# A change to a kernel

A Trainium2 kernel in raw Bass. Each change is traced through the code before it is run; then its result is given, and at the end why.

## The inputs

From the reference program:

~~~python
D_MODEL = 1024
BATCH = 1
SEQ = 512
DEPTH = 1
N_GROUPS = 4
GROUP_WIDTH = D_MODEL // N_GROUPS
HEAD_DIM = 64
GROUP_HEADS = GROUP_WIDTH // HEAD_DIM
CONV_CH = GROUP_WIDTH
CONV_WIDTH = 3
NSA_HEADS = GROUP_HEADS
CMP_LEN = 32
CMP_STRIDE = 16
SLC_LEN = 64
N_SLC = 16
WINDOW = 512
CMP_HIDDEN = GROUP_WIDTH
MLA_HEADS = GROUP_HEADS
Q_LORA = 3 * GROUP_WIDTH // 4
KV_LORA = GROUP_WIDTH // 2
NOPE_DIM = HEAD_DIM
ROPE_DIM = HEAD_DIM // 2
V_DIM = HEAD_DIM
ROPE_THETA = 10000.0
SB_HEADS = GROUP_HEADS
N_BUCKETS = 32
MAX_DISTANCE = 128
D_FF = 4 * D_MODEL
Q_BLOCK = 128
EPS = 1e-6
A_SIZES = [CONV_CH] * 3
NSA_SIZES = [NSA_HEADS * HEAD_DIM] + [HEAD_DIM] * 6 + [3 * NSA_HEADS]
MLA_SIZES = [Q_LORA, KV_LORA, ROPE_DIM]
SB_SIZES = [SB_HEADS * HEAD_DIM] * 3
IN_SIZES = A_SIZES + NSA_SIZES + MLA_SIZES + SB_SIZES
IN_COLS = sum(IN_SIZES)
f32 = jnp.float32
DEPTH_2 = 2
N_MIXERS = 2
CONV_WIDTH_2 = 31
HGRN_HEADS = 8
HGRN_DK = D_MODEL // HGRN_HEADS
CHUNK = 64
def setup_inputs(seed=0):
    out = dict(first_inputs(seed))
    for name, value in second_inputs(seed + 1).items():
        if name != "x":
            out[name + "_2"] = value
    return out
def setup_inputs(seed=0):
    import zlib
    import numpy as np
    out = dict(_drawn_inputs(seed))
    spreads = {}
    factors = {'conv_b': 6.911,
     'nsa_q_norm': 8.0,
     'nsa_k_norm': 8.0,
     'mla_q_a_norm': 7.399,
     'mla_kv_norm': 5.377,
     'mla_q_norm': 8.0,
     'mla_k_norm': 7.435,
     'out_norm_w': 3.776,
     'norm2_w': 3.689,
     'norm1_g_2': 6.578,
     'norm2_g_2': 9.257,
     'ada_b_2': 4.506,
     'conv_dw_b_2': 64.0,
     'conv_ln_g_2': 64.0,
     'conv_ln_b_2': 200.0,
     'hgrn_lb_logits_2': 8.0,
     'hgrn_gn_g_2': 26.929}
    for name, (base, spread) in spreads.items():
        noise = np.random.default_rng([zlib.crc32(name.encode()), seed]).standard_normal(out[name].shape)
        drawn = base * np.exp(spread * noise) if base else spread * noise
        out[name] = __import__('jax').numpy.asarray(drawn.astype(out[name].dtype))
    for name, factor in factors.items():
        out[name] = (out[name] * factor).astype(out[name].dtype)
    return out
~~~

## The kernel

This version passes the check below. Parts that the changes do not touch are left out, as marked.

~~~python
import math
from contextlib import ExitStack
import numpy as np
import concourse.bass as bass
from concourse import mybir
F32 = mybir.dt.float32
F32R = mybir.dt.float32r
I32 = mybir.dt.int32
BF16 = mybir.dt.bfloat16
ALU = mybir.AluOpType
ACT = mybir.ActivationFunctionType
AXX = mybir.AxisListType.X
S = 512
D = 1024
KC = 8
# ... lines 16 to 80 left out
def wide(v, *dims):
    return bass.AP(v.tensor, v.offset, [list(v.ap[0])] + [list(d) for d in dims])
class Engine:
# ... lines 84 to 86 left out
    def wait_ge(self, sem, value):
        if value > self.met.get(id(sem), 0):
            self.e.wait_ge(sem, value)
            self.met[id(sem)] = value
    def did(self, ins):
        ins.then_inc(self.own, 1)
        self.n += 1
        return self.n
    def settle(self):
        self.wait_ge(self.own, self.n)
# ... lines 97 to 101 left out
    def act(self, out, in_, func, **kw):
        self.load_table(func)
        return self.e.activation(out, in_, func, **kw)
class Names:
    pass
class Banks:
# ... lines 108 to 112 left out
        self.mm = 0
    def claim(self, key, b, readers=1, told=True):
        assert key not in self.of
        before = self.emptied[b]
        self.used[b] += told
        self.emptied[b] += readers
        self.of[key] = (b, self.used[b], self.emptied[b])
        return b, before
# ... lines 121 to 123 left out
    def bank(self, key):
        return self.of[key][0]
    def full(self, key):
        b, n, _ = self.of[key]
        return self.full_[b], n
    def evac(self, key):
        b, _, n = self.of[key]
        return self.evac_[b], n
# ... lines 132 to 208 left out
def hgrn_steps():
# ... lines 210 to 213 left out
    def merged(h, more):
        turns, steps, held = project(h, 3) + project(h + 1, 0, 1, 2), [], [("g", h, 2)]
        for step, n in zip([None] + scores(h) + [("ns", h)], (4, 1, 4, 3, 3, 3, 3, 3, 3, 2, 2, 1, 0)):
            steps.append(([step] if step else []) + held)
            held = []
            for _ in range(n):
                steps.append(turns.pop(0))
                _, g, w, q = steps[-1][0]
# ... lines 222 to 231 left out
    last = [[x] for x in scores(7)]
    gate = [x for t in project(7, 3) for x in t]
# ... lines 234 to 255 left out
def allocate(nc, ctx, a):
    P = Program()
    P.nc, P.a = nc, a
    def sb(name, shape, dt=F32, where=ctx):
        return where.enter_context(nc.sbuf_tensor(name, shape, dt))
    def sem(name):
        return ctx.enter_context(nc.semaphore(name))
    P.PS = [ctx.enter_context(nc.psum_tensor(f"ps{i}", [128, 512], F32)) for i in range(8)]
    P.own = {n: sem("own_" + n) for n in ("pe", "act", "dve", "sp")}
    Z = P.Z = Names()
    Z.full, Z.evac = [sem(f"full{b}") for b in range(8)], [sem(f"evac{b}") for b in range(8)]
    P.banks = Banks(Z.full, Z.evac)
    Z.x, Z.con, Z.mla, Z.nsin, Z.oh, Z.sc, Z.sc2, Z.mask = (sem(n) for n in (
        "x_in", "con_in", "mla_in", "ns_in", "oh_in", "scr_out", "scr_in", "mask_in"))
    Z.cond_in = [sem(f"cond_in{i}") for i in range(2)]
    Z.ring = [sem(f"ring{i}") for i in range(NRAW)]
    Z.out = sem("stored")
    Z.whi, Z.wlo, Z.ada, Z.mod, Z.cw1, Z.cond = (sem(n) for n in (
        "w_hi", "w_lo", "ada_col", "mod", "cw1_used", "cond"))
    Z.sq, Z.acc, Z.rs, Z.xn, Z.hh, Z.hl = (sem(n) for n in ("sq", "acc", "rs", "xn", "hh", "hl"))
    Z.sqr, Z.fh, Z.fl = (sem(n) for n in ("hid", "hid_hi", "hid_lo"))
    (Z.kr, Z.sqm, Z.bsum, Z.inv, Z.lat, Z.rot, Z.qr, Z.rq, Z.sb, Z.kk, Z.t8, Z.zeros, Z.bl, Z.pa, Z.pd, Z.lg, Z.hs,
# ... lines 278 to 285 stand in the diff
    Z.xo, Z.eps = sem("x_out"), sem("eps")
    P.xT = sb("xT", [128, KC, S])
    P.hh = sb("hh", [128, KC, S], F32R)
    P.hl = sb("hl", [128, KC, S], F32R)
    P.raw = [sb(f"raw{i}", [128, KC, QC]) for i in range(NRAW)]
    P.WH = [sb(f"wh{i}", [128, KC, QC], F32R) for i in range(NSPLIT)]
    P.WL = [sb(f"wl{i}", [128, KC, QC], F32R) for i in range(NSPLIT)]
    P.vec = sb("vec", [128, NVEC])
    P.con = sb("con", [128, 384])
    P.epst = sb("epst", [128, 1])
    P.mod = sb("mod", [128, 96])
    P.ag = sb("ag", [128, 32])
    P.R = sb("R", [128, S])
    P.ident, P.ones, P.bd = P.con[:, 0:128], P.con[:, 128:256], P.con[:, 256:384]
    P.sq = [sb(f"nrm_sq{i}", [128, S]) for i in range(2)]
    P.acc = sb("nrm_acc", [128, S])
    M = P.M = Names()
    with ExitStack() as ph:
# ... lines 304 to 307 left out
        M.P = [sb(f"mP{i}", [128, S], where=ph) for i in range(2)] + [P.acc]
        M.PT = [sb(f"mPT{i}", [128, S], where=ph) for i in range(2)]
        M.st1 = sb("mst", [128, 16], where=ph)
        M.tA, M.tB = P.sq
# ... lines 312 to 339 left out
        M.C = [Xf[:, 0:S + 1], Xf[:, S + 1:2 * S + 2]]
# ... lines 341 to 357 left out
    P.scr = nc.dram_tensor("scr", [4, 640], F32).ap()
    P.F = {}
    for name in ("ffn", "m0", "m1"):
        with ExitStack() as ph:
            F = P.F[name] = Names()
            F.Hh = sb(name + "Hh", [128, 12, S], F32R, ph)
            F.Hl = sb(name + "Hl", [128, 12, S], F32R, ph)
            F.r = [sb(f"{name}r{i}", [128, S], where=ph) for i in range(2)]
            F.rs = [sb(f"{name}rs{i}", [128, S], where=ph) for i in range(2)]
            if name != "m1":
                F.cb = sb(name + "cond", [128, 1024], where=ph)
                F.junk = sb(name + "junk", [128, 1024], BF16, ph)
# ... lines 370 to 383 stand in the diff
        H.msk = sb("hmsk", [128, 7, 128], I32, ph)
        H.W = [sb(f"hW{i}", [128, 4, S], where=ph) for i in range(2)]
        H.WB = sb("hWB", [128, 2, S], where=ph)
        H.F = [sb(f"hF{i}", [128, 2, S], where=ph) for i in range(2)]
        H.T = sb("hT", [128, 2, S], where=ph)
        H.qs = [sb(f"hq{i}", [128, S], where=ph) for i in range(2)]
        H.sg = [sb(f"hs{i}", [128, S], where=ph) for i in range(2)]
# ... lines 391 to 393 left out
        H.ph = sb("hph", [128, 3, S], F32R, ph)
# ... lines 395 to 397 left out
    P.slabs = slab_list()
    P.index = {s: n for n, s in enumerate(P.slabs)}
    P.split_order = [n for n, s in enumerate(P.slabs) if s[0] in SPLIT_KINDS]
    P.split_pos = {n: p for p, n in enumerate(P.split_order)}
    P.spent = {}
    P.early = {name: P.split_pos[P.index[slab]] + 1 for name, slab in FIRST.items()}
    P.cw1_spent = {}
    return P
def V(P, name, i=0, n=1, p=128):
    o = VOFF[name] + i
    return P.vec[0:p, o:o + n]
# ... lines 409 to 414 left out
def pieces(P, p, part=None):
# ... lines 416 to 420 left out
def diag(x):
    return wide(x[:, 0:1, 0:128], [S + 128, 4], [1, 128])
K1, Q1, K2, Q2 = range(4)
def by_side(w, left, right):
    return wide(w[:, left, 0:1], [512 * (right - left) + 1, 2], [2, 256])
def even_odd(x):
    return x.rearrange("p (n two) -> p two n", two=2)
def outer(x, B):
    return wide(x[:, 0:1], *runs(B, 3))
def inner(x, B):
    return wide(x[:, B:B + 1], *runs(B, 1))
def runs(B, step):
# ... lines 433 to 439 stand in the diff
    Z, PS = P.Z, P.PS
    p = P.split_pos[P.index[slab]]
    xh = xh or (lambda k: P.hh[:, k, :])
    xl = xl or (lambda k: P.hl[:, k, :])
    b, before = P.banks.claim_mm(key) if bank is None else P.banks.claim(key, bank)
    wh, wl = P.WH[p % NSPLIT], P.WL[p % NSPLIT]
    c = slice(128 * m, 128 * m + M)
    out = PS[b][0:M, :]
    pe.wait_ge(Z.evac[b], before)
# ... lines 449 to 462 left out
def pe_whole(*args, **kw):
    for _ in pe_project(*args, **kw):
        pass
def pe_pair(a, b):
    for _ in zip(a, b):
        pass
def pe_row_sum(pe, P, name):
    Z, n = P.Z, NU[name] + 1
    b, before = P.banks.claim_mm(("row", name))
    pe.wait_ge(Z.evac[b], before)
    pe.wait_ge(Z.acc, 6 * n)
    pe.e.matmul(P.PS[b][:, :], P.ones, P.acc[:, :], start=True, stop=False)
    pe.wait_ge(Z.sq, 8 * n)
    pe.e.matmul(P.PS[b][:, :], P.ones, P.sq[1][:, :], start=False, stop=True).then_inc(Z.full[b], 1)
    if name in FIRST:
        b, before = P.banks.claim(("idle", name), 7, readers=0, told=False)
        pe.wait_ge(Z.evac[b], before)
        for _ in range(6):
            pe.e.matmul(P.PS[b][:, 0:384], P.ones, P.con[:, :], start=True, stop=True)
def normed(P, name):
    return lambda k: [(P.Z.hl, HL[name] + k + 1)]
# ... lines 484 to 490 left out
    Z, F, f = P.Z, P.F[name], 32 * ("ffn", "m0", "m1").index(name)
# ... lines 492 to 501 left out
def pe_mix(pe, P):
    Z, M, PS, banks = P.Z, P.M, P.PS, P.banks
    mm, tr = pe.e.matmul, pe.e.transpose
    ident, ones = P.ident, P.ones
    live = {}
    def take(key, b, readers=1, told=True):
        _, before = banks.claim(key, b, readers=readers, told=told)
        pe.wait_ge(Z.evac[b], before)
        return PS[b], b
    def take_mm(key):
        b, before = banks.claim_mm(key)
        pe.wait_ge(Z.evac[b], before)
# ... lines 514 to 517 left out
    for step in MIX_STEPS:
# ... lines 519 to 525 left out
        elif kind == "lsum":
            o, _ = take("cq", 6, told=False)
            x = squares("cq0")
            mm(o[:, :], ones, x[:, :], start=True, stop=False).then_inc(Z.bsum, 1)
            x = squares("cq1")
            mm(o[:, :], ones[0:64, :], x[0:64, :], start=False, stop=True).then_inc(Z.bsum, 1)
            o, _ = take("kv", 7, told=False)
            x = squares("kv")
            mm(o[:, :], ones, x[:, :], start=True, stop=True).then_inc(Z.bsum, 1)
# ... lines 535 to 555 left out
        elif kind == "nsum":
            u = "n" + str(step[1])
            o, _ = take(u, 5 + step[1], told=False)
            x = squares(u)
            mm(o[:, :], P.bd, x[:, :], start=True, stop=True).then_inc(Z.bsum, 1)
        elif kind == "ksum":
            u = "k" + str(step[1])
            o, _ = take(u, 2 + step[1], told=False)
# ... lines 564 to 616 left out
        elif kind == "av":
            J = JOBS[step[1]]
            o, _ = take(step, 6)
# ... lines 620 to 649 left out
        elif kind == "cmpt":
            x = step[1]
            o, _ = take(step, 7)
# ... lines 653 to 668 left out
        elif kind == "kcs":
            o, _ = take("kcsum", 7, told=False)
            x = squares("kc")
            mm(o[0:64, 0:31], ones[0:64, 0:64], x[0:64, 0:31], start=True, stop=True).then_inc(Z.bsum, 1)
# ... lines 673 to 698 left out
        elif kind == "yasum":
            o, b = take("ya", 5)
            pe.wait_ge(Z.yasq, 2)
            mm(o[:, :], ones, M.va, start=True, stop=False)
            mm(o[:, :], ones, M.vb[:, 0:S], start=False, stop=True).then_inc(Z.full[b], 1)
# ... lines 704 to 718 left out
    for c in range(8):
        pe_whole(pe, P, ("wout", c), ("woutb", 0), c % 2, lambda t: out_ready(P, 2 + t % 2),
                 lambda t: P.hh[:, 2 + t % 2, :], lambda t: P.hl[:, 2 + t % 2, :], order=(c // 2 * 2, c // 2 * 2 + 1))
def out_ready(P, k):
    return [(P.Z.hl, HL["wout"] + k + 1)] if k < 2 else [P.banks.evac(("gt", k))]
def weights_made(P, J):
    if not J.soft:
        return P.Z.pd, J.k - 15
    return P.Z.pa, J.k + 1 if J.k < 16 else J.k - 15
# ... lines 728 to 761 stand in the diff
    mm = pe.e.matmul
    live = {}
    lvl = 0
    def level_bank(h):
        nonlocal lvl
        lvl += 1
        return 2 + (lvl - 1) % (3 if h < 7 else 2)
    for step in HGRN_STEPS:
        kind = step[0]
        if kind == "h":
            h, w, q = step[1:]
            c = 4 * h + w
            if q == 0:
                live[c] = pe_project(pe, P, ("h", h, w), ("hin", 4 + c // 2), c % 2, normed(P, "hgrn"), parts=8)
            next(live[c])
        elif kind == "v":
# ... lines 778 to 780 left out
            if half == 0:
                for j in range(4):
                    _, before = banks.claim(("v", x, j), 2 + j)
                    pe.wait_ge(Z.evac[2 + j], before)
# ... lines 785 to 800 left out
        elif kind == "diag":
            h = step[1]
            b, before = banks.claim(step, level_bank(h))
            pe.wait_ge(Z.evac[b], before)
# ... lines 805 to 809 left out
        elif kind == "lv":
            h, l = step[1:]
            w = level_arrays(H, h, l)
            b, before = banks.claim(step, level_bank(h))
            pe.wait_ge(Z.evac[b], before)
# ... lines 815 to 821 left out
        elif kind == "x128":
            h, w = step[1], level_arrays(H, step[1], 7)
            b, before = banks.claim(step, level_bank(h))
            pe.wait_ge(Z.evac[b], before)
# ... lines 826 to 830 left out
        elif kind == "x256":
            h, w = step[1], level_arrays(H, step[1], 8)
            for d in range(2):
                b, before = banks.claim(("x256", h, d), 6 - d)
                q0 = 256 * (1 - d)
                pe.wait_ge(Z.evac[b], before)
# ... lines 837 to 843 left out
        elif kind == "pv":
            h = step[1]
            _, before = banks.claim(step, 5)
            pe.wait_ge(Z.evac[5], before)
# ... lines 848 to 854 left out
        elif kind == "y7":
            _, before = banks.claim("y7", 6)
            pe.wait_ge(Z.evac[6], before)
            pe.wait_ge(Z.os, 8)
            mm(PS[6][:, :], P.ones, H.tmp[:, :], start=True, stop=True).then_inc(Z.full[6], 1)
        elif kind == "ns":
            h, g = step[1], step[1] % 4
            if g == 0:
                _, before = banks.claim(("ns", h // 4), 7, told=False)
                pe.wait_ge(Z.evac[7], before)
            pe.wait_ge(Z.os, h + 1)
            mm(PS[7][32 * g:32 * g + 32, :], P.ones[:, 0:32], H.tmp[:, :], start=True, stop=True).then_inc(Z.ns, 1)
        elif kind == "sc":
            h, g = step[1], step[1] % 4
            _, before = banks.claim(step, 6)
            pe.wait_ge(Z.evac[6], before)
            pe.wait_ge(Z.rs, RS["sc0" if h < 4 else "sc4"])
            mm(PS[6][:, :], across(P.ident, g, 128), P.R[32 * g:32 * g + 32, :], start=True,
               stop=True).then_inc(Z.full[6], 1)
        elif kind == "ho":
# ... lines 875 to 877 left out
            if h == 0:
                b, before = banks.claim(("hout", c), (0, 1, 4, 7, 2, 3)[c])
# ... lines 880 to 899 left out
    P.spent[p] = banks.full(("hout", 5))
# ... lines 901 to 919 left out
def act_split(act, P, p, part=None):
    if p >= len(P.split_order):
        return
    Z, n = P.Z, P.split_order[p]
# ... lines 924 to 928 left out
def act_slab(act, P, slab, part=None):
# ... lines 930 to 932 left out
def act_copy(act, P, key, dst, part=slice(0, 128), cols=slice(0, 512)):
# ... lines 934 to 936 left out
def act_rsqrt(act, P, b, p, n, cols=slice(0, 512)):
# ... lines 938 to 940 left out
    act.act(r, r, ACT.Exp, scale=-0.5).then_inc(P.Z.rs, 1)
def act_square_x(act, P, name, c, ready):
    Z, n = P.Z, NU[name]
    act.wait_ge(*ready)
    if c == 0:
        if n:
            act.wait_ge(*P.banks.full(("row", NAMES[n - 1])))
        dst = P.acc
    else:
        dst = P.sq[c % 2]
# ... lines 951 to 955 left out
    key = ("row", name)
    act.wait_ge(*P.banks.full(key))
    act_rsqrt_of(act, P, key, 128, 1024)
def act_rsqrt_of(act, P, key, p, n, cols=slice(0, 512)):
    P.ln_evac = P.banks.evac(key)[1]
    act_rsqrt(act, P, P.banks.bank(key), p, n, cols)
def act_norm(act, P, name, shift=None):
    Z = P.Z
# ... lines 964 to 981 left out
    Z, F, f = P.Z, P.F[name], 32 * ("ffn", "m0", "m1").index(name)
# ... lines 983 to 1011 left out
        act.did(act.act(o, o, ACT.Ln, scale=1.0 / n, bias=P.epst[0:p, :]))
# ... lines 1013 to 1015 left out
        act.act(o, o, ACT.Exp, scale=-0.5).then_inc(P.Z.inv, 1)
def act_mix(act, P):
    Z, M, PS, banks = P.Z, P.M, P.PS, P.banks
# ... lines 1019 to 1024 left out
    for step in MIX_STEPS:
# ... lines 1026 to 1140 left out
        elif kind == "qk":
# ... lines 1142 to 1146 left out
            if J.soft:
                scale = -1.0
                if J.kind == "mla":
                    act.wait_ge(Z.sb, J.k + 1)
                    scale = M.rq[:, 1, 4 * J.h + J.i:4 * J.h + J.i + 1]
# ... lines 1152 to 1154 left out
            else:
# ... lines 1156 to 1161 left out
                act.act(M.L[J.s][:, 0:J.n], PS[b][:, 0:J.n], ACT.Sigmoid, scale=-0.125).then_inc(Z.evac[b], 1)
# ... lines 1163 to 1173 left out
        elif kind == "hd":
            act.wait_ge(*banks.full(("cmpt", step[1])))
            act.act(M.hd[:, step[1], :, 0:31], PS[7][:, 0:64].rearrange("p (a b) -> p a b", a=2)[:, :, 0:31],
                    ACT.Copy).then_inc(Z.evac[7], 1)
        elif kind == "kcq":
# ... lines 1179 to 1181 left out
            act.act(M.kcT[0:64, 0:31], PS[b][0:64, 0:31], ACT.Copy).then_inc(Z.evac[b], 1)
            act.wait_ge(Z.zeros, 1)
# ... lines 1184 to 1188 left out
        elif kind == "yasq":
            act.wait_ge(*banks.evac(("w", 20)))
            for j, sq in enumerate((M.va, M.vb[:, 0:S])):
                act.act(sq, M.ya[j][:, :], ACT.Square).then_inc(Z.yasq, 1)
        elif kind == "gsq":
# ... lines 1194 to 1196 left out
            else:
                act.wait_ge(*banks.evac(("co", i)))
                act.wait_ge(Z.gate, 1)
# ... lines 1200 to 1202 left out
        elif kind == "brs":
# ... lines 1204 to 1212 left out
            act.act(kc, kc, ACT.Exp, scale=-0.5).then_inc(Z.inv, 1)
            act.act(ya, ya, ACT.Exp, scale=-0.5).then_inc(Z.inv, 1)
            act.act(M.sc[:, 2, 4:12], M.sc[:, 1, 4:12], ACT.Exp, scale=-0.5).then_inc(Z.gr, 1)
        elif kind == "bre":
            act.wait_ge(*banks.full(("w", 14)))
            for j, ready in enumerate(((Z.yan, 1), banks.evac("ya"))):
                act.wait_ge(*ready)
                act.act(P.hh[:, j, :], M.ya[j][:, :], ACT.Copy).then_inc(Z.hh, 1)
        elif kind == "kct":
            act.wait_ge(*banks.evac("kcsum"))
            act.act(M.kcT[64:128, 0:31], M.kcT[0:64, 0:31], ACT.Copy).then_inc(Z.kc, 1)
        elif kind == "cexp":
            act.wait_ge(Z.cl, 1)
            act.act(M.Pc, M.Lc, ACT.Exp, scale=0.125).then_inc(Z.ce, 1)
        elif kind == "cTe":
            act_copy(act, P, "cT", M.PcT)
        elif kind == "grs":
            act.settle()
            act.did(act.act(M.sc[:, 1, 0:4], M.sc[:, 0, 0:4], ACT.Ln, scale=1.0 / 256, bias=P.epst[:, :]))
            act.settle()
            act.act(M.sc[:, 2, 0:4], M.sc[:, 1, 0:4], ACT.Exp, scale=-0.5).then_inc(Z.gr, 1)
            act.load_table(ACT.Ln)
        elif kind == "gte":
            c = step[1]
            act.wait_ge(*banks.full(("gt", c)))
            act.act(P.hh[:, c, :], PS[banks.bank(("gt", c))][:, :], ACT.Copy, scale=V(P, "on", c)).then_inc(Z.hh, 1)
# ... lines 1239 to 1244 left out
        act_square_x(act, P, "ffn", c, P.banks.evac(("wout", c)))
def act_conv(act, P):
    Z, C, PS, banks = P.Z, P.C, P.PS, P.banks
    def gate(j):
        act_slab(act, P, ("cin", j))
        i, b = j % 2, banks.bank(("cb", j))
        act.wait_ge(*banks.full(("cb", j)))
        if j >= 2:
# ... lines 1253 to 1269 stand in the diff
            act.wait_ge(Z.hl, HL["cout"] + j - 1)
        g, b = V(P, "lng", j), V(P, "lnb", j)
        act.act(C.pr[j % 2][:, :], C.y[:, j, :], ACT.Silu, scale=g, bias=b).then_inc(Z.ys, 1)
        act.act(P.hh[:, j, :], C.y[:, j, :], ACT.Silu, scale=g, bias=b).then_inc(Z.hh, 1)
    act.load_table(ACT.Ln)
    act_out(act, P, "cout", "m0")
def act_swap(act, P, h, l):
    Z, H, B = P.Z, P.H, 2 ** l
# ... lines 1278 to 1284 left out
    dst, src = level_arrays(H, h, l + 1)[:, 0:2, :], H.W[h % 2][:, K2:Q2 + 1, :]
    run = [[S, 2], [4 * B, 128 // B], [1, 2 * B]]
    act.act(wide(dst[:, 0, B:B + 1], *run), wide(src[:, 0, B:B + 1], *run), ACT.Copy).then_inc(Z.sw, 1)
def act_hgrn(act, P):
    Z, H, PS, banks = P.Z, P.H, P.PS, P.banks
    act.wait_ge(Z.lbd, 1)
    act.act(H.lb[:, :], H.lb[:, :], ACT.Sigmoid).then_inc(Z.lb, 1)
    for step in HGRN_STEPS:
        kind = step[0]
        if kind == "h":
# ... lines 1295 to 1307 left out
            elif w in (1, 2):
                act.act(H.F[i][:, w - 1, :], PS[b][:, :], ACT.Sigmoid).then_inc(Z.f, 1)
                k = by_side(H.W[i], K1, K2) if w == 1 else by_side(H.W[i], K2, K1)
                act.act(k, even_odd(PS[b][:, :]), ACT.Sigmoid,
                        scale=-1.0).then_inc(Z.evac[b], 1)
            else:
                if h >= 2:
                    act.wait_ge(*banks.evac(("pv", h - 2)))
                act.act(H.sg[i][:, :], PS[b][:, :], ACT.Sigmoid).then_inc(Z.gsig, 1)
        elif kind == "v":
            x, half = step[1:]
            act_slab(act, P, ("hin", 2 * x + half))
            if half:
                for j in range(4):
                    act.wait_ge(*banks.full(("v", x, j)))
                    act.act(H.y[:, 4 * x:4 * x + 4, 128 * j:128 * j + 128],
                            PS[2 + j][:, :].rearrange("p (h d) -> p h d", h=4), ACT.Copy).then_inc(Z.evac[2 + j], 1)
        elif kind == "diag":
# ... lines 1326 to 1330 left out
            act.act(diag(H.AT), PS[b][:, :].rearrange("p (j t) -> p j t", j=4), ACT.Copy).then_inc(Z.evac[b], 1)
        elif kind == "lv":
            act_swap(act, P, *step[1:])
        elif kind == "x128":
# ... lines 1335 to 1337 left out
            act.act(wide(H.AT[:, 0, 128:129], [2 * S + 256, 2], [S - 128, 2], [1, 128]),
                    PS[b][:, :].rearrange("p (a x t) -> p a x t", a=2, x=2), ACT.Copy).then_inc(Z.evac[b], 1)
        elif kind == "x256":
            for d in range(2):
# ... lines 1342 to 1344 left out
                act.act(H.AT[:, 2 * d:2 * d + 2, q0:q0 + 256], PS[b][:, :].rearrange("p (x t) -> p x t", x=2),
                        ACT.Copy).then_inc(Z.evac[b], 1)
        elif kind == "pv":
# ... lines 1348 to 1351 left out
            act.act(H.tmp[:, :], PS[5][:, :], ACT.Square).then_inc(Z.os, 1)
# ... lines 1353 to 1368 left out
        elif kind == "part":
# ... lines 1370 to 1374 left out
            act.act(head_parts(P, h)[0], H.y[:, h, :], ACT.Copy).then_inc(Z.hh, 1)
# ... lines 1376 to 1383 left out
    Z = P.Z
# ... lines 1385 to 1406 left out
def dve_split(dve, P, p, part=None):
    if p >= len(P.split_order):
        return
    Z, n = P.Z, P.split_order[p]
# ... lines 1411 to 1416 left out
def dve_slab(dve, P, slab, part=None):
# ... lines 1418 to 1421 left out
    Z, n = P.Z, NU[name]
# ... lines 1423 to 1426 left out
def dve_norm(dve, P, name, gain, shift=None):
    Z, n = P.Z, NU[name]
# ... lines 1429 to 1456 left out
def dve_out(dve, P, name, after, gate=None):
# ... lines 1458 to 1462 left out
def dve_ffn(dve, P, name, after, gate=None):
    Z, F, f = P.Z, P.F[name], 32 * ("ffn", "m0", "m1").index(name)
# ... lines 1465 to 1509 left out
def dve_mix(dve, P):
    Z, M, PS, banks = P.Z, P.M, P.PS, P.banks
    tt, ts, stt = dve.e.tensor_tensor, dve.e.tensor_scalar, dve.e.scalar_tensor_tensor
# ... lines 1513 to 1516 left out
    for step in MIX_STEPS:
# ... lines 1518 to 1575 left out
        elif kind == "qk":
# ... lines 1577 to 1583 left out
            if J.soft:
# ... lines 1585 to 1588 left out
                if J.kind == "mla":
                    dve.settle()
                    bias, scale = M.mc[:, 512 - n:512], 96 ** -0.5
                else:
                    dve.wait_ge(Z.t8, 1)
                    bias, scale = M.T8[:, J.h, 512 - n:512], 0.125
# ... lines 1595 to 1617 left out
        elif kind == "av":
# ... lines 1619 to 1621 left out
            rs, sm = M.st1[:, 8 + J.u:9 + J.u], M.st1[:, 4 + J.u:5 + J.u]
# ... lines 1623 to 1644 left out
        elif kind == "zeros":
# ... lines 1646 to 1650 left out
            dve.e.memset(M.vb[:, 0:2], 0.0).then_inc(Z.zeros, 1)
        elif kind == "bl":
# ... lines 1653 to 1655 left out
            tt(M.bl[x], src, wide(V(P, "pos", 16 * x, 16), [1, 16], [0, 31]), ALU.add).then_inc(Z.bl, 1)
# ... lines 1657 to 1659 left out
        elif kind == "bre":
# ... lines 1661 to 1663 left out
            stt(kc, kc, V(P, "kn", 0, p=64), PS[7][0:64, 0:31], ALU.mult, ALU.mult).then_inc(Z.evac[7], 1)
            b = banks.bank("ya")
            dve.wait_ge(Z.inv, INVERSE["ya"])
            for j, told in enumerate((Z.yan, Z.evac[b])):
                stt(M.ya[j][:, :], M.ya[j][:, :], V(P, "on", j), PS[b][:, :], ALU.mult, ALU.mult).then_inc(told, 1)
# ... lines 1669 to 1673 left out
            for j in range(2):
                dve.wait_ge(Z.hh, HH["wout"] + j + 1)
                tt(P.hl[:, j, :], M.ya[j][:, :], P.hh[:, j, :].bitcast(F32), ALU.subtract).then_inc(Z.hl, 1)
        elif kind == "toke" and step[1] == 14:
# ... lines 1678 to 1680 left out
            ts(g, PS[b][:, 0:48].rearrange("p (j d) -> p j d", j=4), 1.0, None, ALU.add, ALU.bypass).then_inc(Z.evac[b], 1)
            dve.wait_ge(*banks.evac(("tok", 14)))
            dve.e.reciprocal(g, g).then_inc(Z.gate, 1)
        elif kind == "cl":
            dve.wait_ge(Z.t8, 1)
            dve.wait_ge(Z.zeros, 1)
# ... lines 1687 to 1702 left out
            tt(M.Lc, M.Lc, wide(mx, [1, 16], [0, 32]), ALU.subtract).then_inc(Z.cl, 1)
        elif kind == "cw":
            ss, rs, wg = (M.sc[:, k, :] for k in (1, 2, 3))
# ... lines 1706 to 1714 left out
            dve.wait_ge(Z.gate, 1)
# ... lines 1716 to 1731 left out
        elif kind == "gte":
            c, b = step[1], banks.bank(("gt", step[1]))
            dve.wait_ge(Z.hh, HH["wout"] + HH_OUT[c] + 1)
            stt(P.hl[:, c, :], PS[b][:, :], V(P, "on", c), P.hh[:, c, :].bitcast(F32), ALU.mult,
                ALU.subtract).then_inc(Z.evac[b], 1)
# ... lines 1737 to 1748 left out
def dve_conv(dve, P):
    Z, C, PS, banks = P.Z, P.C, P.PS, P.banks
    tt, ts, stt = dve.e.tensor_tensor, dve.e.tensor_scalar, dve.e.scalar_tensor_tensor
    for i in range(2):
        dve.did(dve.e.memset(C.u[i][:, :], 0.0))
    def gate(j):
        dve_slab(dve, P, ("cin", j))
        i, b = j % 2, banks.bank(("ca", j))
        dve.wait_ge(*banks.full(("ca", j)))
        dve.wait_ge(*banks.evac(("cb", j)))
        if j >= 2:
            dve.wait_ge(*banks.full(("tap", j - 2)))
# ... lines 1761 to 1804 stand in the diff
               ALU.subtract).then_inc(Z.hl, 1)
    dve_out(dve, P, "cout", "m0", lambda c: mcol(P, 0, 2, c))
def dve_hgrn(dve, P):
    Z, H, PS, banks = P.Z, P.H, P.PS, P.banks
    tt, ts, stt = dve.e.tensor_tensor, dve.e.tensor_scalar, dve.e.scalar_tensor_tensor
    dve.e.tensor_tensor(H.lb[:, :], V(P, "lb", 8, 8), V(P, "lb", 0, 8), ALU.subtract).then_inc(Z.lbd, 1)
    dve.wait_ge(Z.lb, 1)
    dve.did(ts(H.omlb[:, :], H.lb[:, :], -1.0, 1.0, ALU.mult, ALU.add))
    def step_up(h, l):
# ... lines 1814 to 1824 left out
        dve.settle()
# ... lines 1826 to 1845 left out
    for step in HGRN_STEPS:
# ... lines 1847 to 1854 left out
        elif kind == "g":
# ... lines 1856 to 1861 left out
            elif w in (1, 2):
# ... lines 1863 to 1873 left out
                if w == 2:
                    if h:
                        dve.wait_ge(*banks.full(("diag", h - 1)))
                    tt(H.kk[:, :], W[:, K1, :], W[:, K2, :], ALU.add).then_inc(Z.ds, 1)
            elif w == 3:
                dve.wait_ge(Z.gsig, h + 1)
                tt(H.sg[i][:, :], H.sg[i][:, :], PS[b][:, :], ALU.mult).then_inc(Z.evac[b], 1)
# ... lines 1881 to 1888 left out
        elif kind in ("ns", "y7"):
# ... lines 1890 to 1893 left out
            if h < 7:
                dve.wait_ge(Z.os, h + 1)
                stt(y, PS[5][:, :], V(P, "gn", h), H.sg[i][:, :], ALU.mult, ALU.mult).then_inc(Z.evac[5], 1)
            else:
                dve.wait_ge(Z.rs, RS["y7"])
                stt(y, PS[5][:, :], V(P, "gn", h), P.R[:, :], ALU.mult, ALU.mult).then_inc(Z.evac[5], 1)
                dve.wait_ge(*banks.evac(("pv", 7)))
                tt(y, y, H.sg[i][:, :], ALU.mult).then_inc(Z.y7, 1)
# ... lines 1902 to 1914 left out
        elif kind == "low":
# ... lines 1916 to 1918 left out
            tt(low, H.y[:, h, :], high.bitcast(F32), ALU.subtract).then_inc(Z.hl, 1)
# ... lines 1920 to 1924 left out
def vector_program(e, P):
    dve = Engine(e, P.own["dve"])
    Z = P.Z
    dve.e.memset(P.epst[:, :], EPS).then_inc(Z.eps, 1)
# ... lines 1929 to 1944 left out
    dve.wait_ge(Z.rs, RS["final"])
    for c in range(KC):
        x = P.xT[:, c, :]
        dve.e.scalar_tensor_tensor(x, x, V(P, "fg", c), P.R[:, :], ALU.mult, ALU.mult).then_inc(Z.xo, 1)
def sync_program(e, P):
    sp = Engine(e, P.own["sp"])
    Z, M, C, H, a, banks = P.Z, P.M, P.C, P.H, P.a, P.banks
    dma = sp.e.dma_start
    def slab(n):
# ... lines 1954 to 1959 left out
                sp.wait_ge(*P.cw1_spent[o])
            else:
                sp.wait_ge(Z.wlo, P.split_pos[o] + 1)
        kind, i = P.slabs[n]
        dma(P.raw[n % NRAW][:, :, :], a[kind][i]).then_inc(Z.ring[n % NRAW], 16)
    def shifts(j):
        i = j % 2
# ... lines 1967 to 1976 stand in the diff
    dma(P.vec[:, :], a["vec"]).then_inc(Z.con, 16)
    for c in range(KC):
        dma(P.xT[:, c, :], a["xT"][c]).then_inc(Z.x, 16)
    for n in range(NRAW):
        slab(n)
    dma(M.ms[:, :], con("ms", 128)).then_inc(Z.nsin, 16)
    dma(M.rel[:, :], a["rel"]).then_inc(Z.nsin, 16)
    dma(M.cw2[:, :, :, :], a["cw2"]).then_inc(Z.nsin, 16)
    dma(M.rev, con("rev", 128)).then_inc(Z.oh, 16)
    dma(M.oh[0], a["con"][0:32, COFF["oh"]:COFF["oh"] + 512]).then_inc(Z.oh, 16)
    dma(M.oh[1], a["con"][0:32, COFF["oh"] + 512:COFF["oh"] + 640]).then_inc(Z.oh, 16)
    dma(M.mc[:, 384:512], con("mc", 128)).then_inc(Z.mla, 16)
    sp.wait_ge(Z.xn, 8)
    dma(M.cs, con("cos", 2 * S)).then_inc(Z.mla, 16)
    dma(M.wq, a["wq"]).then_inc(Z.mla, 16)
    dma(M.wkv, a["wkv"]).then_inc(Z.mla, 16)
    for n in range(NRAW, len(P.slabs)):
        if P.slabs[n - NRAW] == ("win", 10):
            sp.wait_ge(Z.pd, 16)
            for c in range(KC):
                dma(P.xT[:, c, :], a["xT"][c]).then_inc(Z.x, 16)
        if P.slabs[n - NRAW] == ("win", 3):
            sp.wait_ge(*banks.evac(("bias", 0)))
            sp.wait_ge(*banks.evac(("bias", 1)))
            dma(P.scr[:, :], M.t8[:, 0:640]).then_inc(Z.sc, 16)
            sp.wait_ge(Z.sc, 16)
            dma(M.T8[:, :, :], bass.AP(P.scr.tensor, 0, [[1, 128], [640, 4], [1, 512]])).then_inc(Z.sc2, 16)
        for L, name in enumerate(("ffn", "m0")):
            if P.slabs[n - NRAW] == ("ada", 24 * L):
                sp.wait_ge(Z.hl, HL[name] + 1)
                dma(P.F[name].cb[:, :], bass.AP(a["c"].tensor, 0, [[0, 128], [1, 1024]])).then_inc(Z.cond_in[L], 16)
        if P.slabs[n - NRAW] == ("cin", 1):
            sp.wait_ge(Z.rs, RS["conv"])
            dma(C.wv[:, :, :, :], a["wv"]).then_inc(Z.taps, 16)
            dma(C.i32[:, :], a["i32"]).then_inc(Z.taps, 16)
# ... lines 2012 to 2014 left out
        if P.slabs[n - NRAW] == ("hin", 1):
            sp.wait_ge(Z.rs, RS["hgrn"])
            dma(H.msk[:, :, :], a["msk"]).then_inc(Z.mask, 16)
        slab(n)
    for c in range(KC):
        sp.wait_ge(Z.xo, c + 1)
        dma(a["out"][c], P.xT[:, c, :]).then_inc(Z.out, 16)
    sp.wait_ge(Z.out, 16 * KC)
def build(nc, a):
    with ExitStack() as ctx:
        P = allocate(nc, ctx, a)
        block = ctx.enter_context(nc.Block())
        @block.tensor
        def _(e):
            tensor_program(e, P)
        @block.scalar
        def _(e):
            scalar_program(e, P)
        @block.vector
        def _(e):
            vector_program(e, P)
        @block.sync
        def _(e):
# ... lines 2038 to 2067 left out
def lay(x):
# ... lines 2069 to 2073 left out
    ab, ac, au, nq, kc, vc, ks, vs, kw, vw, ng, cq, ckv, kr, sq, sk, sv = (
# ... lines 2075 to 2097 left out
    f["hin"] = np.concatenate([hv, _cols(np.ascontiguousarray(hi[:, :, [0, 1, 2, 4]]).reshape(1024, 4096), 16)])
    f["hout"] = _cols(g["hgrn_w_out_2"][0], 4)
    f["houtb"] = np.zeros((1, 128, 8, 256), np.float32)
    f["houtb"][0, :, 0:4] = g["hgrn_w_out_2"][0][896:].reshape(128, 4, 256)
    ada = g["ada_w_2"].transpose(0, 2, 1).reshape(48, 2, 128, 1024).transpose(0, 2, 1, 3)
    f["ada"] = np.ascontiguousarray(ada.reshape(48, 128, 8, 256))
    f["c"] = np.ascontiguousarray(g["c_2"])
    vec = np.zeros((128, NVEC), np.float32)
    def put(name, v, i=0):
        vec[:v.shape[0], VOFF[name] + i:VOFF[name] + i + v.shape[1]] = v
    def cols(v):
        return v.reshape(-1, 128).T
    put("n1", cols(g["norm1_w"][0]))
    put("cw", g["conv_w"][0].reshape(3, 2, 128).transpose(2, 1, 0).reshape(128, 6))
    put("cb", cols(g["conv_b"][0]))
# ... lines 2113 to 2116 left out
    put("qan", g["mla_q_a_norm"][0][128:, None], 1)
    put("kvn", g["mla_kv_norm"][0][:, None])
    put("mqn", g["mla_q_norm"][0][:, None])
    put("mkn", g["mla_k_norm"][0][:, None])
    put("on", cols(g["out_norm_w"][0]))
    put("n2", cols(g["norm2_w"][0]))
    put("pos", g["cmp_pos"][0].reshape(32, 128).T)
    put("adab", cols(g["ada_b_2"].reshape(-1)))
# ... lines 2125 to 2132 stand in the diff
    put("lnb", cols(g["conv_ln_b_2"][0]))
    put("lb", cols(g["hgrn_lb_logits_2"].reshape(-1)))
    put("gn", cols(g["hgrn_gn_g_2"][0]))
    put("fg", cols(g["final_g_2"]))
    f["vec"] = vec
    f["con"], f["msk"] = constants()
    f["rel"] = np.ascontiguousarray(g["rel_bias"])
    f["cw2"] = np.ascontiguousarray(g["cmp_w2"][0].reshape(2, 2, 128, 64).transpose(2, 0, 1, 3))
    wq = g["mla_wq_b"][0]
    wq4 = wq.reshape(192, 4, 96)
    wqa = np.concatenate([wq4[:, :, 0:64].reshape(192, 256), wq4[:, :, 64:96].reshape(192, 128),
                          np.concatenate([wq4[:, :, 80:96], wq4[:, :, 64:80]], 2).reshape(192, 128)], 1)
    pad = np.zeros((256, 512), np.float32)
    pad[:192] = wqa
    f["wq"] = np.ascontiguousarray(pad.reshape(2, 128, 512).transpose(1, 0, 2))
    wkv = g["mla_wkv_b"][0].reshape(128, 4, 2, 64)
    f["wkv"] = np.ascontiguousarray(wkv.transpose(0, 2, 1, 3).reshape(128, 512))
# ... lines 2150 to 2162 left out
~~~

## The check

Each version is built for the chip and then run in the instruction-level simulator with its race detector on. The run must end, and the outputs must be finite and agree with the reference within bounds. A version can fail by a data race, a semaphore race, a deadlock, NaN or inf, wrong values, a read of memory that it has not written, or a refusal by the build. The simulator fills memory that was never written with NaN and refuses most reads of bytes that still belong to an earlier tile.

## Change 1, to the kernel above

~~~diff
--- before.py
+++ after.py
@@ -278,8 +278,8 @@
      Z.kc, Z.cl, Z.ce, Z.cp, Z.yasq, Z.yan, Z.gr, Z.yn, Z.gate) = (sem("m_" + n) for n in (
         "kr", "sqm", "bsum", "inv", "lat", "rot", "qr", "rq", "sb", "kk", "t8", "zeros", "bl", "pa", "pd", "lg", "hs",
         "kc", "cl", "ce", "cp", "yasq", "yan", "gr", "yn", "gate"))
-    (Z.dg, Z.y, Z.ysum, Z.yc, Z.var_sq, Z.var, Z.yr, Z.ys, Z.taps) = (sem("c_" + n) for n in (
-        "dg", "y", "ysum", "yc", "var_sq", "var", "yr", "ys", "taps_in"))
+    (Z.dg, Z.ysum, Z.yc, Z.var_sq, Z.vs, Z.yd, Z.d2, Z.yr, Z.ys, Z.taps) = (sem("c_" + n) for n in (
+        "dg", "ysum", "yc", "var_sq", "var_sum", "yd", "d_sq", "yr", "ys", "taps_in"))
     Z.u4 = [sem(f"c_shifts_in{i}") for i in range(2)]
     (Z.vw, Z.hw, Z.qsig, Z.f, Z.w, Z.gsig, Z.ds, Z.up, Z.os, Z.ns, Z.y7, Z.lbd, Z.lb, Z.sw) = (sem("h_" + n) for n in (
         "values_half", "hout_used", "qsig", "f", "w", "gsig", "ds", "up", "os", "ns", "y7", "lbd", "lb", "sw"))
@@ -370,14 +370,17 @@
     C = P.C = Names()
     with ExitStack() as ph:
         C.y = sb("cy", [128, KC, S], where=ph)
-        C.u = [sb(f"cu{i}", [128, S + 30], where=ph) for i in range(2)]
-        C.u4 = [sb(f"cus{i}", [128, 4, S + 4 * NG - 4], where=ph) for i in range(2)]
-        C.w4 = [sb(f"cwt{i}", [128, NG, 4, 32], where=ph) for i in range(2)]
-        C.wv = sb("cwv", [128, KC, NG, 4], where=ph)
+        C.u = [sb(f"cu{i}", [128, S + 31], where=ph) for i in range(2)]
+        C.u4 = [sb(f"cus{i}", [128, 4, S + 28], where=ph) for i in range(2)]
+        C.w4 = [sb(f"cwt{i}", [128, 8, 4, 32], where=ph) for i in range(2)]
+        C.wv = sb("cwv", [128, KC, 8, 4], where=ph)
         C.i32 = sb("ci32", [128, 32], where=ph)
         C.sg = [sb(f"csg{i}", [128, S], where=ph) for i in range(2)]
         C.pr = [sb(f"cpr{i}", [128, S], where=ph) for i in range(2)]
         C.mu = sb("cmu", [128, S], where=ph)
+        C.d = sb("cd", [128, S], where=ph)
+        C.d2 = sb("cd2", [128, S], where=ph)
+        C.sq = C.sg + P.sq
     H = P.H = Names()
     with ExitStack() as ph:
         H.y = sb("hy", [128, 8, S], where=ph)
@@ -433,7 +436,10 @@
     return [[4 * B, 128 // B], [step * B, 2]] + ([[1, B]] if B > 1 else [])
 def totals(x, n, first, d, step, e, B):
     return wide(x[:, d, first:first + 1], [4, n // 4], [step + 512 * (e - d), 2], *([[0, B]] if B > 1 else []))
-NG = 5
+GROUPS = (5, 5, 5, 5, 5, 5, 5, 8)
+def shift_copy(P, j, g, s):
+    i, n = j % 2, S + 4 * GROUPS[j] - 4
+    return P.C.u4[i][32 * s:32 * s + 32, g, 0:n], P.C.u[i][32 * g:32 * g + 32, s:s + n]
 def across(x, g, n):
     return wide(x[32 * g:32 * g + 32, 32 * g:32 * g + 1], [0, n])
 def pe_project(pe, P, key, slab, m, need, xh=None, xl=None, M=128, order=range(KC), bank=None, parts=1):
@@ -728,34 +734,37 @@
 def pe_conv(pe, P):
     Z, C, PS, banks = P.Z, P.C, P.PS, P.banks
     mm = pe.e.matmul
-    def pair(j):
-        for m in range(2):
-            pe_whole(pe, P, (("ca", j), ("cb", j))[m], ("cin", j), m, normed(P, "conv"))
+    def total(key, b, x, ready, first, last):
+        if first:
+            _, before = banks.claim(key, b)
+            pe.wait_ge(Z.evac[b], before)
+        pe.wait_ge(*ready)
+        t = mm(PS[b][:, :], P.ones, x, start=first, stop=last)
+        if last:
+            t.then_inc(Z.full[b], 1)
     pe_pair(*(pe_project(pe, P, (k, 0), ("cin", 0), m, normed(P, "conv"), parts=8) for m, k in enumerate(("ca", "cb"))))
     for j in range(KC):
         i = j % 2
         if j < 7:
-            pair(j + 1)
+            pe_whole(pe, P, ("ca", j + 1), ("cin", j + 1), 0, normed(P, "conv"))
+            if j == 6:
+                total("mean", 2, P.acc[:, :], (Z.ysum, 5), True, True)
+            pe_whole(pe, P, ("cb", j + 1), ("cin", j + 1), 1, normed(P, "conv"))
         b, before = banks.claim(("tap", j), 4 + i)
+        if j == 7:
+            total("dev", 6, C.y[:, 6, :], (Z.yc, 7), True, False)
         pe.wait_ge(Z.evac[b], before)
         pe.wait_ge(Z.u4[i], 256 * (j // 2 + 1))
         pe.wait_ge(Z.dg, j + 1)
-        for q in range(NG):
+        n = GROUPS[j]
+        for q in range(n):
             for g in range(4):
                 t = mm(PS[b][32 * g:32 * g + 32, :], C.w4[i][:, q, g, :], C.u4[i][:, g, 4 * q:4 * q + S], start=q == 0,
-                       stop=q == NG - 1)
+                       stop=q == n - 1)
         t.then_inc(Z.full[b], 1)
-    _, before = banks.claim("mean", 2)
-    pe.wait_ge(Z.evac[2], before)
-    pe.wait_ge(Z.ysum, 6)
-    mm(PS[2][:, :], P.ones, P.acc[:, :], start=True, stop=False)
-    pe.wait_ge(*banks.evac(("tap", 7)))
-    mm(PS[2][:, :], P.ones, C.y[:, 7, :], start=False, stop=True).then_inc(Z.full[2], 1)
-    _, before = banks.claim("var", 3, told=False)
-    pe.wait_ge(Z.evac[3], before)
-    for j in range(KC):
-        pe.wait_ge(Z.var_sq, j + 1)
-        mm(PS[3][:, :], P.ones, C.sg[j % 2][:, :], start=j == 0, stop=j == 7).then_inc(Z.var, 1)
+    total("var", 3, P.acc[:, :], (Z.vs, 6), True, False)
+    total("dev", 6, C.y[:, 7, :], banks.evac(("tap", 7)), False, True)
+    total("var", 3, C.sq[2][:, :], (Z.var_sq, 8), False, True)
     pe_out(pe, P, "cout", normed(P, "cout"))
 def pe_hgrn(pe, P):
     Z, H, PS, banks = P.Z, P.H, P.PS, P.banks
@@ -1253,17 +1262,34 @@
             act.wait_ge(*banks.evac(("ca", j - 2)))
         act.act(C.sg[i][:, :], PS[b][:, :], ACT.Sigmoid).then_inc(Z.evac[b], 1)
     for j in range(KC):
+        if j == 7:
+            act.wait_ge(*banks.full("mean"))
+            act.act(C.mu[:, :], PS[2][:, :], ACT.Copy, scale=1.0 / 768).then_inc(Z.evac[2], 1)
         gate(j)
+    act.wait_ge(*banks.evac(("ca", 7)))
+    act.wait_ge(*banks.full(("tap", 5)))
+    for g in (2, 3):
+        for s in range(4):
+            act.e.dma_start(*shift_copy(P, 7, g, s)).then_inc(Z.u4[1], 16)
     act.load_table(ACT.Ln)
-    act.wait_ge(*banks.full("mean"))
-    act.act(C.mu[:, :], PS[2][:, :], ACT.Copy, scale=1.0 / 1024).then_inc(Z.evac[2], 1)
     for j in range(KC):
-        act.wait_ge(Z.yc, j + 1)
-        if j >= 2:
-            act.wait_ge(Z.var, j - 1)
-        act.act(C.sg[j % 2][:, :], C.y[:, j, :], ACT.Square).then_inc(Z.var_sq, 1)
-    act.wait_ge(Z.var, 8)
-    act_rsqrt_of(act, P, "var", 128, 1024)
+        act.wait_ge(*((Z.yc, j + 1) if j < 7 else banks.evac(("tap", 7))))
+        if j == 7:
+            dst = C.sq[2]
+            act.wait_ge(Z.vs, 3)
+        elif j:
+            dst = C.sq[(j - 1) % 4]
+            if j > 4:
+                act.wait_ge(Z.vs, j - 4)
+        else:
+            dst = P.acc
+        act.act(dst[:, :], C.y[:, j, :], ACT.Square).then_inc(Z.var_sq, 1)
+    act.wait_ge(*banks.full("dev"))
+    act.act(C.d[:, :], PS[6][:, :], ACT.Copy, scale=1.0 / 1024).then_inc(Z.evac[6], 1)
+    act.wait_ge(*banks.evac("var"))
+    act.did(act.act(P.R[:, :], P.R[:, :], ACT.Ln, bias=P.epst[:, :]))
+    act.settle()
+    act.act(P.R[:, :], P.R[:, :], ACT.Exp, scale=-0.5).then_inc(Z.rs, 1)
     for j in range(KC):
         act.wait_ge(Z.yr, j + 1)
         if j >= 2:
@@ -1761,44 +1787,69 @@
         dve.settle()
         tt(C.u[i][:, 15:15 + S], PS[b][:, :], C.sg[i][:, :], ALU.mult).then_inc(Z.evac[b], 1)
     def stationary(j):
+        n = GROUPS[j]
         if j >= 2:
             dve.wait_ge(*banks.full(("tap", j - 2)))
         dve.wait_ge(Z.taps, 32)
-        tt(C.w4[j % 2][:, :, :, :].rearrange("p q g c -> p (q g) c"),
-           wide(C.i32[:, 0:1], [0, 4 * NG], [1, 32]),
-           wide(C.wv[:, j, 0, 0:1], [1, 4 * NG], [0, 32]), ALU.mult).then_inc(Z.dg, 1)
+        tt(C.w4[j % 2][:, 0:n, :, :].rearrange("p q g c -> p (q g) c"),
+           wide(C.i32[:, 0:1], [0, 4 * n], [1, 32]),
+           wide(C.wv[:, j, 0, 0:1], [1, 4 * n], [0, 32]), ALU.mult).then_inc(Z.dg, 1)
     gate(0)
     stationary(0)
-    first = 4 * NG
-    for j in range(KC):
-        i, y = j % 2, C.y[:, j, :]
+    for j in range(7):
+        i, y, first = j % 2, C.y[:, j, :], 4 * GROUPS[j]
         dve.wait_ge(*banks.evac(("ca", j)))
         dve.did(ts(y, C.u[i][:, first:first + S], V(P, "dww", j * 31 + first), V(P, "dwb", j), ALU.mult, ALU.add))
         for k in range(first + 1, 31):
             dve.settle()
             dve.did(stt(y, C.u[i][:, k:k + S], V(P, "dww", j * 31 + k), y, ALU.mult, ALU.add))
-        if j < 7:
-            gate(j + 1)
-            stationary(j + 1)
-        b = banks.bank(("tap", j))
+        gate(j + 1)
+        stationary(j + 1)
         dve.settle()
-        dve.wait_ge(*banks.full(("tap", j)))
-        tt(y, y, PS[b][:, :], ALU.add).then_inc(Z.evac[b], 1)
-        if 0 < j < 7:
+        if j < 6:
+            dve.wait_ge(*banks.full(("tap", j)))
+            tt(y, y, PS[banks.bank(("tap", j))][:, :], ALU.add).then_inc(Z.evac[banks.bank(("tap", j))], 1)
+        if 0 < j < 6:
             dve.wait_ge(*banks.evac(("tap", j)))
             if j > 1:
                 dve.wait_ge(Z.ysum, j - 1)
             else:
                 dve.wait_ge(*banks.full(("row", "conv")))
             tt(P.acc[:, :], C.y[:, 0, :] if j == 1 else P.acc[:, :], y, ALU.add).then_inc(Z.ysum, 1)
+    dve.wait_ge(*banks.evac("mean"))
+    for j in range(6):
+        y = C.y[:, j, :]
+        tt(y, y, C.mu[:, :], ALU.subtract).then_inc(Z.yc, 1)
+    b, y = banks.bank(("tap", 6)), C.y[:, 6, :]
+    dve.wait_ge(*banks.full(("tap", 6)))
+    tt(y, y, PS[b][:, :], ALU.add).then_inc(Z.evac[b], 1)
+    dve.wait_ge(*banks.evac(("tap", 6)))
+    tt(y, y, C.mu[:, :], ALU.subtract).then_inc(Z.yc, 1)
+    for j in range(1, 7):
+        dve.wait_ge(Z.var_sq, j + 1)
+        dve.wait_ge(Z.vs, j - 1)
+        tt(P.acc[:, :], P.acc[:, :], C.sq[(j - 1) % 4][:, :], ALU.add).then_inc(Z.vs, 1)
+    b = banks.bank(("tap", 7))
+    dve.wait_ge(*banks.full(("tap", 7)))
+    stt(C.y[:, 7, :], PS[b][:, :], V(P, "dwb", 7), C.mu[:, :], ALU.add, ALU.subtract).then_inc(Z.evac[b], 1)
+    dve.wait_ge(*banks.evac("dev"))
+    tt(C.d2[:, :], C.d[:, :], C.d[:, :], ALU.mult).then_inc(Z.d2, 1)
+    dve.wait_ge(Z.d2, 1)
+    dve.wait_ge(*banks.full("var"))
+    stt(P.R[:, :], PS[3][:, :], 1.0 / 1024, C.d2[:, :], ALU.mult, ALU.subtract).then_inc(Z.evac[3], 1)
     dve.wait_ge(*banks.evac(("tap", 7)))
-    dve.wait_ge(*banks.evac("mean"))
-    for j in range(KC):
-        tt(C.y[:, j, :], C.y[:, j, :], C.mu[:, :], ALU.subtract).then_inc(Z.yc, 1)
+    def centre(j):
+        if j < KC:
+            y = C.y[:, j, :]
+            tt(y, y, C.d[:, :], ALU.subtract).then_inc(Z.yd, 1)
+    for j in range(3):
+        centre(j)
     dve.wait_ge(Z.rs, RS["var"])
     for j in range(KC + 1):
         if j < KC:
+            dve.wait_ge(Z.yd, j + 1)
             tt(C.y[:, j, :], C.y[:, j, :], P.R[:, :], ALU.mult).then_inc(Z.yr, 1)
+        centre(j + 3)
         if j:
             dve.wait_ge(Z.hh, HH["cout"] + j)
             tt(P.hl[:, j - 1, :], C.pr[(j - 1) % 2][:, :], P.hh[:, j - 1, :].bitcast(F32),
@@ -1967,10 +2018,9 @@
         if j >= 2:
             sp.wait_ge(*banks.full(("tap", j - 2)))
         sp.wait_ge(*banks.evac(("ca", j)))
-        for g in range(4):
+        for g in range(4) if j < 7 else (0, 1):
             for s in range(4):
-                dma(C.u4[i][32 * s:32 * s + 32, g, :],
-                    C.u[i][32 * g:32 * g + 32, s:s + S + 4 * NG - 4]).then_inc(Z.u4[i], 16)
+                dma(*shift_copy(P, j, g, s)).then_inc(Z.u4[i], 16)
     def con(name, n):
         return a["con"][:, COFF[name]:COFF[name] + n]
     dma(P.con[:, :], a["con"][:, 0:384]).then_inc(Z.con, 16)
@@ -2125,8 +2175,9 @@
     put("g1", cols(g["norm1_g_2"].reshape(-1)))
     put("g2", cols(g["norm2_g_2"].reshape(-1)))
     put("dww", g["conv_dw_w_2"][0].reshape(31, 8, 128).transpose(2, 1, 0).reshape(128, 248))
-    taps = g["conv_dw_w_2"][0][0:4 * NG].reshape(NG, 4, 8, 4, 32)
-    f["wv"] = np.ascontiguousarray(taps.transpose(1, 4, 2, 0, 3).reshape(128, 8, NG, 4))
+    taps = np.zeros((32, 1024), np.float32)
+    taps[0:31] = g["conv_dw_w_2"][0].reshape(31, 1024)
+    f["wv"] = np.ascontiguousarray(taps.reshape(8, 4, 8, 4, 32).transpose(1, 4, 2, 0, 3).reshape(128, 8, 8, 4))
     f["i32"] = np.ascontiguousarray(np.tile(np.eye(32, dtype=np.float32), (4, 1)))
     put("dwb", cols(g["conv_dw_b_2"][0]))
     put("lng", cols(g["conv_ln_g_2"][0]))
~~~

### Trace

1. Hunks in diff order.
   - Semaphores: `Z.y` and `Z.var` go, `Z.vs`, `Z.yd`, `Z.d2` come (nine become ten).
   - Buffers: `C.u` becomes 543 wide, `C.u4` 4x540, `C.w4` and `C.wv` have eight groups, `C.d` and `C.d2` are new, and `C.sq = C.sg + P.sq`.
   - `NG` becomes `GROUPS`, and `shift_copy` is new.
   - `pe_conv`: `total`; "mean" on bank 2 between `ca7` and `cb7`, "dev" on bank 6, "var" on bank 3, and eight tap groups for j=7.
   - `act_conv`: `C.mu` before `gate(7)`, eight DMAs issued from ACT, new squares, `C.d`, and Ln/Exp in `P.R`.
   - `dve_conv`: `stationary` sizes, loop to 7, centring, square sums, y7, variance, and `centre`.
   - `shifts(7)` issues only g=0,1. The host `wv` is padded to 32 taps.

2. Bounds. For j=7, n = 512+32-4 = 540. `C.u[i][.., s:s+n]` ends at 3+540 = 543, the new width. `C.u4` holds 512+28 = 540, and the moving operand at q=7 is 28:540. For j<7, n=528 and q ends at 4, so the read is 16:528. Columns 527:543 of `C.u` come from `memset(C.u[i][:, :], 0.0)`, so they are written. Tap 31 has weight zero from `np.zeros((32, 1024))`, and zero times zero is finite.

3. Weights. `wv` is reshaped (q,s,j,g,c) and transposed to (s,c,j,q,g), so row 32s+c matches the partition used by `shift_copy`. `wide(C.wv[:, j, 0, 0:1], [1, 4*n], ..)` reads 20 or 32 of the 32 entries for that j. The `w4` slice 0:n merges q and g contiguously.

4. Does the split DMA count add up? Each j gives 16 DMAs x 16 = 256. For j=7 there are 8 from SP and 8 from ACT, and PE waits for 1024, the full total. Could ACT's increments meet PE's earlier wait of 768? ACT first waits `full(("tap", 5))`, which follows that wait, so they cannot. That wait also frees `u4[1]`. `evac(("ca", 7))` orders the read of `C.u[1]` after DVE's write. DMAs from ACT are legal, per the Trainium skill's DMA page.

5. Does "mean" deadlock? PE at j=6 runs `ca7`, then waits `(Z.ysum, 5)`. DVE increments `ysum` for j=1..5, five times. The fifth needs `gate(6)` (`ca6` and `cb6`, issued in PE's j=5 trip) and tap 5, issued in that trip too. `dg` 6 comes from DVE j=4. ACT waits `full("mean")` only after its `gate(6)`. So the sum is reached.

6. Does ACT's mean wait hold back the split of `cin 7` that `ca7` needs? `act_slab` is left out. The guard `if p >= len(P.split_order): return` and `P.early` = position + 1 point to splitting ahead of the named slab, so `cin 7` would be split in `gate(6)`. The body is unseen, so a small doubt remains. The next slab's split already waited for DVE's `gate(7)`, which came after tap 5, so SP's slab order gains no new kind of dependence.

7. Rest of the cycle. `gate(7)` on ACT needs `cb7`, issued after the mean. DVE `gate(7)` waits for `cb7` to be evacuated and for tap 5. Tap 6 needs `dg` 7 (DVE j=5) and the j=6 shifts. DVE then waits for evac mean, subtracts six chunks, waits for tap 6, adds it and makes `yc` 7. PE had issued tap 6 before `total("dev", .., (Z.yc, 7))`. Tap 7 then needs `dg` 8, made in DVE's j=6 trip, and 1024 on `u4[1]`. All of these are reachable.

8. Squares. ACT writes y0² to `P.acc`. PE's mean read of it is over, because ACT waited for full mean. Slots for j=1..7 are sq0,1,2,3,0,1,2. j=5 waits `vs` 1, j=6 waits 2 and j=7 waits 3; these are the DVE additions that read j=1, 2 and 3. sq0 and sq1 are `C.sg`, last read by DVE in gates 6 and 7, and ACT waited for evac `ca7`. The `P.sq` bytes were last used in the conv norm, upstream of every `cin` product.

9. DVE sums. Trip j waits `var_sq` j+1 and `vs` j-1, so the in-place `P.acc` has a wait between write and read. `vs` ends at 6, the value PE waits for. The y7 square is added by PE after `var_sq` 8.

10. Tail. DVE writes y7 from bank 5, bias and `mu`. PE closes "dev" after evac tap 7, then waits `var_sq` 8; ACT makes that after the same evac. ACT copies `C.d`; DVE squares it, waits `d2` and full var, and writes `P.R`. ACT waits evac var, runs Ln, settles and runs Exp, with one `rs` increment as before. No wait points backwards.

11. Does an interleaved group lose its bits? "dev" stays open on bank 6 while taps use bank 5 and "var" uses bank 3. The Trainium skill's PSUM page says a `first_mm` clears only its own bank, so the partial sum survives. Each new group waits for its bank's `before` count.

12. Values. `mu` is the sum of chunks 0..5 over 768, so those centred chunks sum to zero. The true mean minus `mu` is the centred sum of y6 and y7 over 1024, which is `C.d`. The variance is E[(y-mu)²]-d², as `stt(P.R, PS[3], 1.0/1024, C.d2, mult, subtract)` computes. `centre` subtracts `d` before the multiply. Chunk 7 gets `dwb` once and 31 taps once.

13. Overwrites by `centre`. It changes y after evac dev (PE has read y6 and y7) and after full var (all eight squares are done). Each multiply waits `yd` j+1. ACT's Silu waits `yr`. `centre(j+3)` touches a different chunk.

14. Operands and space. Each stt has one PSUM input, and all start at partition 0. The C phase totals 16384+4344+17280+8192+1024+128+4096+4096+2048+4096 = 61688 bytes, below the ffn phase's 63488. `sg`, `pr`, `mu`, `d` and `d2` now lie over ffn's `Hl` tail, `r`, `rs`, `cb` and `junk`. `sg` is written after `cb0`, which needs the finished conv norm and so the end of the ffn products. `mu` and `d` come much later. The m0 `cb` load waits `HL["m0"] + 1`, after all C reads.

15. Weighing. No fault is found in the printed lines. The riskiest new access is the ACT-issued copy into `u4[1]`, closed by `act.wait_ge(*banks.full(("tap", 5)))` and PE's wait for 1024. The remaining doubts are the unseen `act_slab` body, which would give a deadlock, and any unseen use of `NG`. The forecast is a pass.

Verdict before the run: it passes the check (chance of passing: 86 in 100).

### Result

The version passed the check. It also gave the right result on a Trainium2 chip.

## Why change 1 passed

A near version deadlocked:

~~~text
DeadlockException: Deadlock detected!
simulate(): machine quiescent with 48 timeline(s) still parked — deadlock:
  core 0 I-10507: parked on SemWait { wait: SyncWait { sync_type: semaphore, id: 184, ant_name: Some("c_yr"), wait_mode: sem_ge_imm, wait_value: Some(1), wait_reg: None }, receive_overhead_ns: 8 }
  core 0 I-13299: parked on SemWait { wait: SyncWait { sync_type: semaphore, id: 117, ant_name: Some("evac5"), wait_mode: sem_ge_imm, wait_value: Some(41), wait_reg: None }, receive_overhead_ns: 7 }
[cut]
~~~

From that version to this one (the hunks that bear on the fault; one other is left out):

~~~diff
--- before.py
+++ after.py
@@ -764,5 +764,5 @@
         t.then_inc(Z.full[b], 1)
     total("var", 3, P.acc[:, :], (Z.vs, 6), True, False)
-    total("dev", 6, C.y[:, 7, :], (Z.yc, 8), False, True)
+    total("dev", 6, C.y[:, 7, :], banks.evac(("tap", 7)), False, True)
     total("var", 3, C.sq[2][:, :], (Z.var_sq, 8), False, True)
     pe_out(pe, P, "cout", normed(P, "cout"))
@@ -1274,5 +1274,5 @@
     act.load_table(ACT.Ln)
     for j in range(KC):
-        act.wait_ge(Z.yc, j + 1)
+        act.wait_ge(*((Z.yc, j + 1) if j < 7 else banks.evac(("tap", 7))))
         if j == 7:
             dst = C.sq[2]
@@ -1287,5 +1287,5 @@
     act.wait_ge(*banks.full("dev"))
     act.act(C.d[:, :], PS[6][:, :], ACT.Copy, scale=1.0 / 1024).then_inc(Z.evac[6], 1)
-    act.wait_ge(Z.w2, 1)
+    act.wait_ge(*banks.evac("var"))
     act.did(act.act(P.R[:, :], P.R[:, :], ACT.Ln, bias=P.epst[:, :]))
     act.settle()
@@ -1832,10 +1832,10 @@
     b = banks.bank(("tap", 7))
     dve.wait_ge(*banks.full(("tap", 7)))
-    stt(C.y[:, 7, :], PS[b][:, :], V(P, "dwb", 7), C.mu[:, :], ALU.add, ALU.subtract).then_inc(Z.yc, 1)
+    stt(C.y[:, 7, :], PS[b][:, :], V(P, "dwb", 7), C.mu[:, :], ALU.add, ALU.subtract).then_inc(Z.evac[b], 1)
     dve.wait_ge(*banks.evac("dev"))
     tt(C.d2[:, :], C.d[:, :], C.d[:, :], ALU.mult).then_inc(Z.d2, 1)
     dve.wait_ge(Z.d2, 1)
     dve.wait_ge(*banks.full("var"))
-    stt(P.R[:, :], PS[3][:, :], 1.0 / 1024, C.d2[:, :], ALU.mult, ALU.subtract).then_inc(Z.w2, 1)
+    stt(P.R[:, :], PS[3][:, :], 1.0 / 1024, C.d2[:, :], ALU.mult, ALU.subtract).then_inc(Z.evac[3], 1)
     dve.wait_ge(*banks.evac(("tap", 7)))
     def centre(j):
~~~

The rule comes from the code. `claim` adds `readers` (one by default) to `emptied[b]`, and `banks.evac(key)` returns the count so reached, so each claim needs that many increments of its bank's `Z.evac`: one each for tap 7 and "var". Tap 7 is claimed on bank 5, "var" on bank 3. Here the instruction that reads each bank pays: the stt writing `C.y[:, 7, :]` ends in `.then_inc(Z.evac[b], 1)`, the one writing `P.R` in `.then_inc(Z.evac[3], 1)`.

The near version sent these increments to `Z.yc` and `Z.w2`, but kept `dve.wait_ge(*banks.evac(("tap", 7)))`. Its message shows I-13299 parked on `evac5` at 41, and I-10507 on `c_yr` at 1. The message names no engines. Likely the first is that DVE wait, with 41 the count for tap 7. The second is likely ACT, past `Z.w2` and waiting for `Z.yr`, which DVE increments only later.

Moving the increment also needed the two consumers changed. `Z.yc` now ends at 7, so PE's "dev" total and ACT's last square wait on `banks.evac(("tap", 7))`.

The unpaid `evac3` would probably have parked the later `("v", x, j)` claim of bank 3. The message's visible lines do not show that; not run alone.

The trace in hindsight. The forecast was right. Steps 8 to 10 decided it: step 10 follows the tail through evac tap 7, full var and evac var to the single `rs` increment. It relies on those two evac counts being met but never sets each claim's `readers=1` beside its increment, the point where the near version broke. Step 15 ranks the ACT-issued copy as riskiest instead.

The counts 256, 768 and 1024, `ysum` 5, `vs` 6, and 61688 against 63488 bytes recount correctly.

Step 6 rested on a guess about the left-out `act_slab`. The pass settles that doubt and the one about an unseen use of `NG`.

To carry over. When a change moves or adds a reader of a PSUM bank under a claim counter, set each claim's `readers` beside the `then_inc` on that bank's evac semaphore. An increment redirected to a private semaphore leaves later evac waits short, and a moved one needs its consumers' waits moved too.
